# A change to a kernel

A Trainium2 kernel in Tile. Each change is traced through the code before it is run; then its result is given, and at the end why.

## The inputs

From the reference program:

~~~python
D_MODEL = 1024
BATCH = 1
SEQ = 1024
DEPTH = 1
CHUNK = 64
EPS = 1e-6
D_MIX = D_MODEL
D_S5 = D_MIX // 2
S5_GROUP = 16
S5_GROUPS = D_S5 // S5_GROUP
S5_STATE = 64
DT_MIN = 1e-3
DT_MAX = 1e-1
D_RET = D_MIX - D_S5
RET_HEADS = 8
RET_HEAD_DIM = D_RET // RET_HEADS
ROPE_BASE = 10000.0
D_IN = D_S5 + 4 * D_RET
N_GROUPS = 4
EXPERTS_PER_GROUP = 8
N_EXPERTS = N_GROUPS * EXPERTS_PER_GROUP
TOP_K = 2
D_EXPERT = 512
MOE_BLOCK = 128
kernel_name = 'hymba_s5_retention_hiermoe_block'
~~~

## The kernel

This version passes the check below. Parts that the changes do not touch are left out, as marked.

~~~python
# ... lines 1 to 5 stand in the diff
from concourse import mybir
from concourse._compat import with_exitstack
F32 = mybir.dt.float32
F32R = mybir.dt.float32r
BF = mybir.dt.bfloat16
I32 = mybir.dt.int32
U32 = mybir.dt.uint32
AF = mybir.ActivationFunctionType
ALU = mybir.AluOpType
AX = mybir.AxisListType
PSUM = bass.MemoryType.PSUM
DRAM = bass.MemoryType.DRAM
P = 128
T = 1024
D = 1024
NT = T // P
HOLD = 2
NHL = dict(hi=4, lo=3)
LOADS = (3, 2, 2, 2, 2, 2, 0)
KD = D // P
EPS = 1e-6
NG = 32
NB = 4
NE = 32
CAP = 96
NBLK = -(-T // CAP)
OOB = 1 << 20
NW = 18
FILL = (1, 1, 0)
NQ = 2, 6
EARLY = ("g", 0), ("g", 1), ("u", 1)
NE0 = len(EARLY)
QG = 1
VA = 3
# ... lines 40 to 46 stand in the diff
_CC = {}
def _consts():
    cols, off = [], 0
    def put(name, a):
        nonlocal off
        a = np.ascontiguousarray(a, dtype=np.float32).reshape(P, -1)
        _CC[name] = (off, a.shape[1])
        cols.append(a)
        off += a.shape[1]
    gam = 1.0 - 2.0 ** (-5.0 - np.arange(8, dtype=np.float64))
    s = np.arange(P, dtype=np.float64)
    put('ident', np.eye(P))
    put('tri', s[:, None] < s[None, :])
    put('sg', np.where(s < 64, -1.0, 1.0))
    put('sgn', np.where(s < 64, 1.0, -1.0))
# ... lines 62 to 64 left out
    put('cos', np.cos(ang).reshape(NT, P, half).transpose(1, 0, 2))
    put('sin', np.sin(ang).reshape(NT, P, half).transpose(1, 0, 2))
    m = (gam[None, :, None] ** (-(s[:, None, None] + 1.0))) * 0.125
    m = m * (s[None, None, :] >= s[:, None, None])
    put('mask', np.concatenate([m[:, 0::2], m[:, 1::2]], axis=1))
# ... lines 70 to 74 left out
    return np.concatenate(cols, axis=1)
_consts()
_NC = _CC['qcos'][0]
def _layout(i):
# ... lines 79 to 84 left out
    w_in = np.concatenate([w_in[:, :512][:, perm], w_in[:, 512:1024][:, qperm], w_in[:, 1024:]], axis=1)
    def pieces(w, k, f):
# ... lines 87 to 91 left out
    o['w_in'] = pieces(w_in, 2, 512)
    o['xT'] = pieces(o['xT'], 2, 512)
    o['w_glu'] = pieces(i['s5_w_glu'][0][perm][:, perm], 2, 512)
    w_out = i['w_out'][0]
    o['w_out'] = np.concatenate([w_out[:512][perm], w_out[512:]], axis=0)
    o['vecs'] = np.concatenate([i['norm1_w'][0].reshape(8, P).T, i['s5_b_glu'][0][perm].reshape(4, P).T,
                                i['norm2_w'][0].reshape(8, P).T], axis=1)
    two = lambda t: np.concatenate([t, t], axis=0)
    par = [two(i['s5_a_re'][0].T), two(i['s5_a_im'][0].T), np.broadcast_to(i['s5_log_dt'][0], (P, NG))]
    o['s5p'] = np.concatenate(par, axis=1)
    b = [i['s5_b_re'][0].transpose(1, 0, 2), i['s5_b_im'][0].transpose(1, 0, 2)]
    c = [i['s5_c_re'][0].transpose(2, 0, 1), i['s5_c_im'][0].transpose(2, 0, 1)]
    o['s5b'] = np.stack([np.concatenate(b, 0), np.concatenate(b[::-1], 0)], axis=1)
    o['s5c'] = np.stack([np.concatenate(c, 0), np.concatenate(c[::-1], 0)], axis=1)
    o['s5d'] = i['s5_d'][0].reshape(NG, 16).T
    rw = np.concatenate([i['router_group_w'][0], i['router_expert_w'][0]], axis=1)
    o['rw'] = rw.reshape(KD, P, 36).transpose(1, 0, 2)
    o['rb'] = np.concatenate([i['router_group_b'], i['router_expert_b']], axis=1)
# ... lines 110 to 112 left out
    for k, n in (('moe_w_gate', 4), ('moe_w_up', 4), ('moe_w_down', 2)):
        o[k] = pieces(i[k][0], n, 2048 // n)[:, :, 0]
    return {k: f(v) for k, v in o.items()}
def bc(ap, n, axis):
    a = ap.unsqueeze(axis)
    shape = list(a.shape)
    shape[axis] = n
    return a.to_broadcast(shape)
@with_exitstack
def hybrid_block(ctx: ExitStack, tc: tile.TileContext, a: dict, out: bass.AP, dbg=None):
    nc = tc.nc
    dbg = dbg or {}
    V, S, G, TE = nc.vector, nc.scalar, nc.gpsimd, nc.tensor
    def pool(name, bufs=1, side="left", space=None, stack=None):
        kw = dict(name=name, bufs=bufs, reuse_waits="tile")
# ... lines 128 to 133 left out
    def dscr(name, shape, dt=F32):
        return drp.tile(list(shape), dt, name=name)
# ... lines 136 to 142 left out
    h_d = dscr("h_d", (T, D))
    hn_d = dscr("hn_d", (T, D))
    cp = pool("const")
    n_g = _CC['cos'][0]
    st_c = ctx.enter_context(ExitStack())
# ... lines 148 to 158 left out
    st_p = ctx.enter_context(ExitStack())
    st_0 = ctx.enter_context(ExitStack())
    ps_mm = pool("ps_mm", bufs=3, space=PSUM, stack=st_p)
    ps_x = pool("ps_x", bufs=5, space=PSUM, stack=st_0)
    st_r = ctx.enter_context(ExitStack())
    px = pool("px", side="right", stack=st_r)
    st_m = ctx.enter_context(ExitStack())
# ... lines 166 to 179 left out
    xh, xl = zip(*([px.tile([P, KD, 512], F32R, name=f"x{c}{j}") for c in "hl"] for j in range(2)))
    rowsT = cp.tile([P, 20], F32, name="rowsT")
    nc.scalar.dma_start(rowsT, a['vecs'])
    rn1 = cp.tile([P, NT], F32, name="rn1")
# ... lines 184 to 188 left out
        S.activation(junk, src, AF.Square, accum_out=ssum)
        V.tensor_scalar(out=ssum, in0=ssum, scalar1=1.0 / n, scalar2=EPS, op0=ALU.mult, op1=ALU.add)
        G.tensor_tensor(out=r, in0=ssum, in1=half_c[0:r.shape[0], 0:1], op=ALU.pow)
    def table_step(eng, ct, stb, tt, n, fc, fs):
        lo, hi = slice(0, n), slice(n, 2 * n)
        fc, fs, t = bc(fc, n, 2), bc(fs, n, 2), tt[:, :, 0:n]
        eng.tensor_tensor(out=ct[:, :, hi], in0=ct[:, :, lo], in1=fc, op=ALU.mult)
        eng.tensor_tensor(out=t, in0=stb[:, :, lo], in1=fs, op=ALU.mult)
        eng.tensor_tensor(out=ct[:, :, hi], in0=ct[:, :, hi], in1=t, op=ALU.subtract)
        eng.tensor_tensor(out=stb[:, :, hi], in0=ct[:, :, lo], in1=fs, op=ALU.mult)
        eng.tensor_tensor(out=t, in0=stb[:, :, lo], in1=fc, op=ALU.mult)
        eng.tensor_tensor(out=stb[:, :, hi], in0=stb[:, :, hi], in1=t, op=ALU.add)
    def s5_params(p0):
# ... lines 202 to 213 left out
        G.tensor_tensor(out=ml, in0=lr, in1=dt, op=ALU.mult)
        G.tensor_tensor(out=th, in0=li, in1=dt, op=ALU.mult)
# ... lines 216 to 221 left out
        G.tensor_scalar(out=kk, in0=th, scalar1=1.0 / TWO_PI, scalar2=MAGIC, op0=ALU.mult, op1=ALU.add)
        G.tensor_scalar(out=kk, in0=kk, scalar1=MAGIC, scalar2=None, op0=ALU.subtract)
# ... lines 224 to 226 left out
        for j, c in enumerate((c1, c2, c3)):
            G.tensor_scalar(out=k2, in0=kk, scalar1=c, scalar2=None, op0=ALU.mult)
            G.tensor_tensor(out=rr, in0=th if j == 0 else rr, in1=k2, op=ALU.subtract)
        G.tensor_scalar(out=rr, in0=rr, scalar1=3.1415925, scalar2=-3.1415925, op0=ALU.min, op1=ALU.max)
        S.activation(es[:, 1, :], rr, AF.Sin)
        S.activation(kk, rr, AF.Abs)
        G.tensor_scalar(out=kk, in0=kk, scalar1=-1.0, scalar2=math.pi / 2, op0=ALU.mult, op1=ALU.add)
        S.activation(ec[:, 1, :], kk, AF.Sin)
        tmp, tmpv = sm("tmp", 4), p0.tile([P, 1, NG // 2], F32, name="sp_tmpv")
        def cmul(oc, os, ac, as_, bcs, bsn, n, eng=G):
# ... lines 237 to 239 left out
            eng.tensor_tensor(out=oc, in0=oc, in1=t, op=ALU.subtract)
# ... lines 241 to 243 left out
        for n in (1, 2, 4):
            lo, hi = slice(1, n + 1), slice(n + 1, 2 * n + 1)
            mn, cn_, sn_ = (bc(t[:, n, :], n, 1) for t in (mp, ec, es))
            G.tensor_tensor(out=mp[:, hi, :], in0=mp[:, lo, :], in1=mn, op=ALU.mult)
            cmul(ec[:, hi, :], es[:, hi, :], ec[:, lo, :], es[:, lo, :], cn_, sn_, n)
# ... lines 249 to 252 left out
        G.tensor_tensor(out=par[:, 17:25, :], in0=mp[:, 1:9, :], in1=ec[:, 1:9, :], op=ALU.mult)
        G.tensor_tensor(out=par[:, 25:33, :], in0=mp[:, 1:9, :], in1=es[:, 1:9, :], op=ALU.mult)
        for j, t in enumerate((ec, es)):
            for h in range(2):
                hp = slice(64 * h, 64 * h + 64)
                S.copy(pp[hp, j, :].rearrange("p (c j) -> p c j", j=NB),
# ... lines 259 to 279 left out
        G.tensor_tensor(out=den, in0=lr, in1=lr, op=ALU.mult)
        G.tensor_tensor(out=t1, in0=li, in1=li, op=ALU.mult)
        G.tensor_tensor(out=den, in0=den, in1=t1, op=ALU.add)
        V.reciprocal(den, den)
        G.tensor_scalar(out=am, in0=ar, scalar1=-1.0, scalar2=None, op0=ALU.add)
        G.tensor_tensor(out=t1, in0=am, in1=lr, op=ALU.mult)
        G.tensor_tensor(out=t2, in0=ai, in1=li, op=ALU.mult)
        G.tensor_tensor(out=t1, in0=t1, in1=t2, op=ALU.add)
        G.tensor_tensor(out=par[:, 33, :], in0=t1, in1=den, op=ALU.mult)
        G.tensor_tensor(out=t1, in0=ai, in1=lr, op=ALU.mult)
        G.tensor_tensor(out=t2, in0=am, in1=li, op=ALU.mult)
        G.tensor_tensor(out=t1, in0=t1, in1=t2, op=ALU.subtract)
        G.tensor_tensor(out=par[:, 34, :], in0=t1, in1=den, op=ALU.mult)
        G.tensor_scalar(out=cxs, in0=cxy[:, 0], scalar1=C('sgn')[:, 0:1], scalar2=None, op0=ALU.mult)
        G.tensor_copy(cy, cxy[:, 1])
        zsg = sm("zsg", 2)
        G.tensor_scalar(out=zsg, in0=par[:, 33:35, :], scalar1=C('sg')[:, 0:1], scalar2=None, op0=ALU.mult)
# ... lines 297 to 299 left out
        bx, by = bxy[:, 0], bxy[:, 1]
        G.tensor_tensor(out=bb, in0=bx, in1=zr, op=ALU.mult)
        G.tensor_tensor(out=bt, in0=by, in1=zis, op=ALU.mult)
        G.tensor_tensor(out=bb, in0=bb, in1=bt, op=ALU.add)
        G.tensor_tensor(out=bw, in0=by, in1=zrs, op=ALU.mult)
        G.tensor_tensor(out=bt, in0=bx, in1=zi, op=ALU.mult)
        G.tensor_tensor(out=bw, in0=bw, in1=bt, op=ALU.subtract)
    wr_in = {}
    def later(d, after=(0, 3)):
        tc.add_manual_dep(d.ins, wr_in[after].ins.name, SYNC, reason="what is needed first is loaded first")
    def w_raw(blk, c):
        raw = px.tile([P, 2, 512], F32, tag="wraw", bufs=2, name=f"wr{blk}_{c}")
        wr_in[blk, c] = nc.sync.dma_start(raw.rearrange("p k f -> p (k f)"), a['w_in'][c, blk])
        return raw
    def w_parts(blk, c):
        return tuple(px.tile([P, 2, 512], F32R, tag=t, bufs=5, name=f"{t}{blk}_{c}") for t in ("whi", "wlo"))
    def w_piece(blk, c):
        raw, (hi, lo) = w_raw(blk, c), w_parts(blk, c)
        S.copy(hi, raw)
        V.tensor_tensor(out=lo, in0=raw, in1=hi.bitcast(F32), op=ALU.subtract)
        return hi, lo
    def load_split(blk):
        return tuple(zip(*(w_piece(blk, c) for c in range(4))))
    def x_piece(hlf, c):
        raw = p0.tile([P, 2, 512], F32, tag="xt", bufs=5, name=f"xr{hlf}_{c}")
        nc.sync.dma_start(raw.rearrange("p k t -> p (k t)"), a['xT'][c, hlf])
        for j in range(2):
            x_parts(raw[:, j, :], hlf, 2 * c + j)
    def x_parts(raw, hlf, k):
        S.activation(xh[hlf][:, k, :], raw, AF.Copy, scale=rowsT[:, k:k + 1])
        V.scalar_tensor_tensor(out=xl[hlf][:, k, :], in0=raw, scalar=rowsT[:, k:k + 1],
                               in1=xh[hlf][:, k, :].bitcast(F32), op0=ALU.mult, op1=ALU.subtract)
    def first_pieces():
        xr = p0.tile([P, 2, 512], F32, tag="xt", bufs=5, name="xr0_0")
        wr = px.tile([P, 2, 512], F32, tag="wraw", bufs=2, name="wr0_0")
        hi, lo = w_parts(0, 0)
# ... lines 336 to 351 left out
        S.activation(dgs[i], ident, AF.Copy, scale=rn1[:, i:i + 1])
# ... lines 353 to 358 left out
    def u_mm(pt, ct, k, hlf, wp):
        hi, lo = wp
# ... lines 361 to 371 left out
        V.tensor_tensor(out=ut[ct][:, :, hlf * 64:(hlf + 1) * 64], in0=pt.rearrange("p (c s) -> p s c", s=8),
                        in1=rrow[:, hlf * 512:(hlf + 1) * 512].rearrange("p (c s) -> p s c", s=8), op=ALU.mult)
        if hlf == 1:
            nc.sync.dma_start(u_d[ct].rearrange("s m c -> m s c"), ut[ct])
    def u_block():
        pts = [psx(f"u{ct}_0") for ct in range(4)]
# ... lines 378 to 435 left out
    def q_tile(w, i):
        hlf, g, t = i // 4, i // 2 % 2, i % 2
        hs_ = slice(hlf * 512, (hlf + 1) * 512)
        if i % 4 == 0:
            for nm in ("qcos", "qsin"):
                qs_[nm] = pq_.tile([P, 512], F32, tag="ks", bufs=2, name=f"{nm}{hlf}")
# ... lines 442 to 460 left out
        S.activation(gs, pt, AF.Copy, scale=rn1[:, i:i + 1])
        gt = pq_.tile([P, 512], F32, tag="kt", bufs=2, name=f"gt{i}")
        S.activation(gt, gs, AF.Tanh, scale=0.5)
        V.scalar_tensor_tensor(out=gs, in0=gt, scalar=1.0, in1=gs, op0=ALU.add, op1=ALU.mult)
        G.tensor_tensor(out=gt, in0=gs, in1=rnw, op=ALU.mult)
        nc.sync.dma_start(g_d[i * P:(i + 1) * P, :], gt)
    def s5_mats(b):
        gs = slice(b * NB, (b + 1) * NB)
        def tl(tag, bufs=1, dims=(NB, P)):
# ... lines 470 to 479 left out
        V.tensor_tensor(out=v4(q), in0=it(1), in1=vec(bb), op=ALU.mult)
        V.tensor_tensor(out=v4(t), in0=it(9), in1=vec(bw), op=ALU.mult)
        G.tensor_tensor(out=q, in0=q, in1=t, op=ALU.subtract)
        wc1 = tl("wc1", 3, (NB, 9, 16))
        t = tmp("b")
        S.copy(wc1[:, :, 0, :], cxs[:, gs, :])
        V.tensor_tensor(out=wc1[:, :, 1:9, :], in0=it(17), in1=vec(cxs), op=ALU.mult)
        V.tensor_tensor(out=v4(t), in0=it(25), in1=vec(cy), op=ALU.mult)
        G.tensor_tensor(out=wc1[:, :, 1:9, :], in0=wc1[:, :, 1:9, :], in1=v4(t), op=ALU.subtract)
# ... lines 489 to 495 left out
        S.copy(kt, pl[0:16].rearrange("p (g s h) -> p g s h", s=8, h=16))
        dg = ps5.tile([16, NB, 16], F32, tag="dg", bufs=1, name=f"dg_{b}")
        G.tensor_tensor(out=dg, in0=bc(ident[0:16, 0:16], NB, 1), in1=bc(sd[:, gs], 16, 2), op=ALU.mult)
        G.tensor_tensor(out=kt[:, :, 0, :], in0=kt[:, :, 0, :], in1=dg, op=ALU.add)
# ... lines 500 to 503 left out
        S.copy(w1, pt.rearrange("p (g m) -> p g m", m=P))
        s5s[b] = dict(w1=w1, wc1=wc1)
    s5t = {}
    def s5_pack(ct):
        ps_ = slice(ct * NB, (ct + 1) * NB)
        for nm, t in (("c", cb), ("s", sb)):
            s5t[nm] = ps5.tile([P, NB, P], F32, tag="t" + nm, bufs=1, name=f"t{nm}_{ct}")
            S.copy(s5t[nm][:, :, 0:16], t[:, ps_, :])
# ... lines 512 to 514 left out
    def s5_tabs(b):
# ... lines 516 to 522 left out
        for t, s in ((cc, s5t["c"]), (ss, s5t["s"])):
            nc.sync.dma_start(t[there], s[here])
            S.copy(t[here], s[here])
        dec = ps5.tile([P, NB, P], F32, tag="dec", bufs=1, name=f"dec_{b}")
        S.copy(dec, bc(par[:, 0, gs], P, 2))
# ... lines 528 to 533 left out
    def s5_toep(ct):
        tp, kt = tps[ct % 2], s5k.pop(ct)
# ... lines 536 to 538 left out
    fl = lambda t: t.rearrange("p g c -> p (g c)")
    def t5(nm, b):
        return ps5.tile([P, NB, P], F32, tag=nm, bufs=2, name=f"{nm}_{b}")
# ... lines 542 to 544 left out
    def s5_x(b):
# ... lines 546 to 551 left out
        S.copy(fl(xs), x1)
        swap(xw, xs)
        cc, ss, inc, sgn = r['cc'], r['ss'], xw, C('sgn')[:, 0:1]
        V.tensor_tensor(out=fl(xs), in0=fl(xs), in1=fl(cc), op=ALU.mult)
        V.scalar_tensor_tensor(out=fl(xw), in0=fl(xw), scalar=sgn, in1=fl(ss), op0=ALU.mult, op1=ALU.mult)
        V.tensor_tensor(out=fl(xs), in0=fl(xs), in1=fl(xw), op=ALU.add)
        V.tensor_tensor_scan(out=fl(inc), data0=fl(r['dec']), data1=fl(xs), initial=0.0, op0=ALU.mult, op1=ALU.add)
        V.tensor_tensor(out=cc[:, :, 1:P], in0=inc[:, :, 0:P - 1], in1=cc[:, :, 1:P], op=ALU.mult)
        V.scalar_tensor_tensor(out=ss[:, :, 1:P], in0=inc[:, :, 0:P - 1], scalar=sgn, in1=ss[:, :, 1:P],
                               op0=ALU.mult, op1=ALU.mult)
        G.memset(cc[:, :, 0:1], 0.0)
    def s5_y(b):
        ct, g0 = b // 2, (b % 2) * NB
        r, u, tp = s5s.pop(b), s5u[ct][:, g0:g0 + NB], tps[ct % 2][:, g0:g0 + NB]
        py = ps_5.tile([P, 512], F32, tag="y", bufs=1, name=f"y_{b}")
# ... lines 567 to 572 left out
        S.activation(fl(yv), py, AF.Gelu_apprx_tanh)
        nc.sync.dma_start(y_d[ct, :, g0:g0 + NB, :], yv)
    vss = {}
    def v_proj(w, i):
        pt = proj(*w, i, f"v{i}")
        vss[i] = pa.tile([P, 512], F32, tag="vs", bufs=3, name=f"vs{i}")
        S.activation(vss[i], pt, AF.Copy, scale=rn1[:, i:i + 1])
    def v_front(i):
# ... lines 581 to 591 left out
        scs = [psx(f"sc{i}_{aa}") for aa in range(2)]
# ... lines 593 to 596 left out
        at = []
        for aa in range(2):
            am = pa.tile([P, 4, P], F32, tag="am", bufs=3, name=f"am{i}_{aa}")
            V.tensor_tensor(out=am.rearrange("p h t -> p (h t)"), in0=scs[aa],
                            in1=C('mask')[:, aa * 512:(aa + 1) * 512], op=ALU.mult)
            at.append(am)
        return i, qT, lk, lg, at
    def v_back(i, qT, lk, lg, at):
        b, vs = i % 2, vss.pop(i)
        po = psx(f"po{i}")
        for j in range(4):
# ... lines 608 to 610 left out
            for aa in range(2):
                h = 2 * j + aa
                TE.matmul(po[:, h * 64:(h + 1) * 64], at[aa][:, j, :], vs[:, h * 64:(h + 1) * 64],
                          start=(i == 0), stop=(i == 0 or aa == 1))
        if i < NT - 1:
# ... lines 616 to 631 left out
        V.tensor_reduce(out=mu, in_=po3, axis=AX.X, op=ALU.add)
        V.tensor_scalar_mul(out=mu, in0=mu, scalar1=1.0 / 64)
        oc = pa.tile([P, 8, 64], F32, tag="oc", bufs=2, name=f"oc{i}")
        V.tensor_tensor(out=oc, in0=po3, in1=bc(mu, 64, 2), op=ALU.subtract)
# ... lines 636 to 638 left out
        V.tensor_reduce(out=vr, in_=sq, axis=AX.X, op=ALU.add)
        ep = pa.tile([P, 8], F32, tag="ep", bufs=2, name=f"ep{i}")
        G.tensor_scalar(out=ep, in0=C('epst'), scalar1=ri2[:, i:i + 1], scalar2=None, op0=ALU.mult)
        V.scalar_tensor_tensor(out=vr, in0=vr, scalar=1.0 / 64, in1=ep, op0=ALU.mult, op1=ALU.add)
        rs = pa.tile([P, 8], F32, tag="rs", bufs=2, name=f"rs{i}")
        G.tensor_tensor(out=rs, in0=vr, in1=half_c, op=ALU.pow)
        og = pa.tile([P, 8, 64], F32, tag="og", bufs=2, name=f"og{i}")
        G.tensor_tensor(out=oc, in0=oc, in1=lg.rearrange("p (h e) -> p h e", e=64), op=ALU.mult)
        G.tensor_tensor(out=og, in0=oc, in1=bc(rs, 64, 2), op=ALU.mult)
        nc.sync.dma_start(yr_d[i * P:(i + 1) * P, :], og.rearrange("p h e -> p (h e)"))
    st_g = ctx.enter_context(ExitStack())
    def glu():
# ... lines 651 to 653 left out
        for c in range(2):
            raw = px.tile([P, 2, 512], F32, tag="wraw", bufs=2, name=f"graw{c}")
            nc.sync.dma_start(raw.rearrange("p k f -> p (k f)"), a['w_glu'][c, 0])
            S.copy(gh[:, 2 * c:2 * c + 2, :], raw)
            V.tensor_tensor(out=gl[:, 2 * c:2 * c + 2, :], in0=raw, in1=gh[:, 2 * c:2 * c + 2, :].bitcast(F32),
                            op=ALU.subtract)
        bgh = pg.tile([P, 4], F32, name="bgh")
        V.tensor_scalar_mul(out=bgh, in0=rowsT[:, 8:12], scalar1=0.5)
        yo = [pg.tile([P, P, 8], F32, name=f"yo{j}") for j in range(4)]
        for hf in range(2):
# ... lines 664 to 666 left out
            yh = pg.tile([P, 4, 512], F32R, tag="yh", bufs=2, name=f"yh{hf}")
            yl = pg.tile([P, 4, 512], F32R, tag="yl", bufs=1, name=f"yl{hf}")
            yf = yt.rearrange("p k t c -> p k (t c)")
            S.copy(yh, yf)
            V.tensor_tensor(out=yl, in0=yf, in1=yh.bitcast(F32), op=ALU.subtract)
            for j in range(4):
                pt = ps_mm.tile([P, 512], F32, tag="mm", name=f"z{hf}_{j}")
                n = 0
                js = slice(j * P, (j + 1) * P)
                for l, r in ((gh, yh), (gl, yh), (gh, yl)):
# ... lines 677 to 679 left out
                sg = pg.tile([P, 4, P], F32, tag="sg", bufs=2, name=f"sg{hf}_{j}")
                S.activation(sg.rearrange("p t c -> p (t c)"), pt, AF.Tanh, scale=0.5, bias=bgh[:, j:j + 1])
# ... lines 682 to 691 left out
    G.tensor_scalar(out=rnw, in0=rnw, scalar1=0.5, scalar2=None, op0=ALU.mult)
    st_0.close()
    st_q = ctx.enter_context(ExitStack())
    pq_ = pool("pq", side="right", stack=st_q)
    st_5 = ctx.enter_context(ExitStack())
# ... lines 697 to 703 left out
    slots = [(f, blk, i) for f, blk in blocks for i in range(NT)]
    wsp = {1: w1}
    pos = 0
    def fill(n):
        nonlocal pos
        for _ in range(n):
# ... lines 710 to 723 left out
    for b in range(NBT):
        s5_x(b)
        fill(FILL[0])
        if b > 0:
            with tc.issue_after(last_mm[0].ins):
# ... lines 729 to 745 left out
    fill(99)
    glu()
    st_g.close()
    st_q.close()
    st_c.close()
    pwc = pool("pwc")
    st_v = ctx.enter_context(ExitStack())
    pa = pool("pa", stack=st_v)
    cst_v[0] = pa.tile([P, _NC - n_a], F32, name="cst_v")
    nc.sync.dma_start(cst_v[0], a['consts'][:, n_a:_NC])
    ri2 = pa.tile([P, NT], F32, name="ri2")
    V.tensor_tensor(out=ri2, in0=rn1, in1=rn1, op=ALU.mult)
    V.reciprocal(ri2, ri2)
    Rs = [pa.tile([P, 4, P], F32, name=f"R{j}") for j in range(2)]
    for t in Rs:
# ... lines 761 to 773 stand in the diff
        hi, lo = wo[:, 0:D], wo[:, D:2 * D]
        S.copy(hi, raw)
        V.tensor_tensor(out=lo, in0=raw, in1=hi.bitcast(F32), op=ALU.subtract)
        woh.append(hi)
        wol.append(lo)
    slots_of["c"] = pwc
    w = load_split(3)
    for i in range(VA):
        v_proj(w, i)
    nxt = v_front(0)
    for i in range(NT):
        cur = nxt
        if i + 1 < NT and VF:
            nxt = v_front(i + 1)
        if i + VA < NT:
            v_proj(w, i + VA)
        v_back(*cur)
        if i + 1 < NT and not VF:
            nxt = v_front(i + 1)
        if i == WOI:
            for k in range(4):
                wo_piece(k, pws.tile([P, D], F32, tag="ws", bufs=3, name=f"woraw{k}"))
# ... lines 796 to 799 left out
    slots_of.update(b=pool("pwb"), a=pool("pwa", side="right"))
    wq, wl, nq = {}, [], [NQ[0]]
    def early(name):
        return pw0.tile([P, 2048], F32, tag="w", bufs=NE0, name=name)
    def wr_load(e, nm, half_):
        nm_ = f"w{nm}{e}_{half_}"
        t = early(nm_) if e == 0 and (nm, half_) in EARLY else slot(nm_)
        if nm == "h":
            d = nc.sync.dma_start(t.rearrange("p (k f) -> p k f", f=D),
                                  h_d[half_ * 256:half_ * 256 + 256, :].rearrange("(k p) f -> p k f", p=P))
        else:
            d = nc.sync.dma_start(t, a[dict(g='moe_w_gate', u='moe_w_up', d='moe_w_down')[nm]][e, half_])
        if len(wl) >= nq[0]:
            tc.add_manual_dep(d.ins, wl[-nq[0]].name, SYNC, reason="no more than so many loads of weights under way")
        wl.append(d.ins)
        wq[(e, nm, half_)] = t
    worder = []
    for e in range(NE):
# ... lines 818 to 821 left out
    worder += [(NE - 1, "d", 0), (NE - 1, "d", 1)]
    worder += [(NE, "h", t) for t in range(NT // 2)]
    NDONE = [0]
    def next_loads(n):
        while n > 0 and worder and (worder[0][1] != "h" or NDONE[0] >= NE - 1):
            wr_load(*worder.pop(0))
            n -= 1
        return n
    st_b = ctx.enter_context(ExitStack())
    pb = pool("pb", side="right", stack=st_b)
    st_o = ctx.enter_context(ExitStack())
    pw0 = pool("pw0")
    pst = pool("pst", stack=st_o)
    def s4(tag, bufs, name, shape=(D,), dt=F32):
# ... lines 836 to 838 left out
    for k in range(4, KD):
        wo_piece(k, s4("hn" if k % 2 else "hT", 1, f"woraw{k}"))
    rw = pb.tile([P, KD, 36], F32, name="rw")
    nc.sync.dma_start(rw, a['rw'])
    V.tensor_tensor(out=rw, in0=rw, in1=bc(rowsT[:, 12:20], 36, 2), op=ALU.mult)
    rb = pb.tile([P, 36], F32, name="rb")
    nc.sync.dma_start(rb, a['rb'].to_broadcast([P, 36]))
    n2 = pb.tile([P, D], F32, name="n2")
    nc.sync.dma_start(n2, a['norm2_w'].to_broadcast([P, D]))
# ... lines 848 to 854 left out
    small = dict(allow_small_or_imprecise_dtypes=True)
    G.iota(io32, pattern=[[1, 32]], base=0, channel_multiplier=0, **small)
    iof = pl_.tile([P, NT], F32, name="iof")
    G.iota(iof, pattern=[[P, NT]], base=-OOB, channel_multiplier=1, **small)
    ios = pl_.tile([P, CAP], F32, name="ios")
    G.iota(ios, pattern=[[1, CAP]], base=0, channel_multiplier=0, **small)
    apos = pl_.tile([P, 2 * NT], F32, name="apos")
    aexp = pl_.tile([P, 2 * NT], F32, name="aexp")
    aval = pl_.tile([P, 2 * NT, 2], F32, name="aval")
    G.tensor_copy(aval[:, :, 0].rearrange("p (i k) -> p i k", k=2), bc(iof, 2, 2))
    lacc = pl_.tile([CAP, 2, 32], F32, name="lacc")
    G.memset(lacc, 0.0)
    tok = pl_.tile([CAP, 32], I32, name="tok")
# ... lines 868 to 870 left out
    def out_front(i):
# ... lines 872 to 881 left out
        p3 = pt.rearrange("p (j t) -> p j t", t=P)
        rt = pst.tile([P, 2, 4, P], F32R, tag="rt", bufs=1, name=f"rt{i}")
        st = pst.tile([P, 2, 4, P], F32R, tag="st", bufs=1, name=f"st{i}")
        for dst, src in ((st, ysi), (rt, p3)):
            S.copy(dst[:, 0], src)
            V.tensor_tensor(out=dst[:, 1], in0=src, in1=dst[:, 0].bitcast(F32), op=ALU.subtract)
        return h, st, rt
    hn_last = []
    def out_back(i, h, st, rt):
        sl = slice(i * P, (i + 1) * P)
        pts = [ps_mm.tile([P, 512], F32, tag="mm", name=f"o{i}_{hf}") for hf in range(2)]
        order = [(k, hf) for kk in (0, 4) for hf in range(2) for k in range(kk, kk + 4)]
        if i == NT - 1:
            order.sort()
        for k, hf in order:
            m, cs = (st if k < 4 else rt)[:, :, k % 4, :], slice(hf * 512, (hf + 1) * 512)
            for n, (l, r) in enumerate(((m[:, 0], woh), (m[:, 0], wol), (m[:, 1], woh))):
                TE.matmul(pts[hf], l, r[k][:, cs], start=(k == 0 and n == 0), stop=(k == KD - 1 and n == 2))
            if k == KD - 1:
                V.tensor_tensor(out=h[:, cs], in0=pts[hf], in1=h[:, cs], op=ALU.add)
        last = i == NT - 1
        if not last:
            ins = nc.sync.dma_start(h_d[sl, :], h)
# ... lines 905 to 907 left out
        if last:
            c0, c1 = slice(0, 512), slice(512, D)
# ... lines 910 to 912 left out
            V.tensor_scalar(out=ss[:, 0:1], in0=ss[:, 0:1], scalar1=1.0 / D, scalar2=EPS, op0=ALU.mult, op1=ALU.add)
            G.tensor_tensor(out=rr, in0=ss[:, 0:1], in1=half_c[:, 0:1], op=ALU.pow)
            S.activation(hn[:, c1], h[:, c1], AF.Copy, scale=rr[:, 0:1])
            hn_last.append(G.tensor_tensor(out=hn[:, c1], in0=hn[:, c1], in1=n2[:, c1], op=ALU.mult))
            V.scalar_tensor_tensor(out=hn[:, c0], in0=h[:, c0], scalar=rr[:, 0:1], in1=n2[:, c0],
                                   op0=ALU.mult, op1=ALU.mult)
        else:
            rstd_of(h, D, ss[:, 0:1], rr, hn)
            V.scalar_tensor_tensor(out=hn, in0=h, scalar=rr[:, 0:1], in1=n2, op0=ALU.mult, op1=ALU.mult)
        d = nc.sync.dma_start(hn_d[sl, :], hn)
        if last:
            ins = d
            with tc.issue_after(d.ins):
                nc.sync.dma_start(h_d[sl, :], h)
        return h, rr, ins
    def sm_of(i):
        return lambda tag, dims, dt=F32: pb.tile([P, *dims], dt, tag="r_" + tag, bufs=2, name=f"r_{tag}{i}")
    def route_pick(i, h, rr):
        sm = sm_of(i)
        hT = s4("hT", 1, f"hT{i}", (KD, P))
        for q in range(2):
            pt = psx(f"hTp{i}_{q}")
# ... lines 935 to 937 left out
            (V.tensor_copy if q else S.copy)(hT[:, 4 * q:4 * q + 4, :], pt.rearrange("p (j t) -> p j t", t=P))
        pl = psx(f"lg{i}", "l")
        for k in range(KD):
            TE.matmul(pl[:, 0:36], hT[:, k, :], rw[:, k, :], start=(k == 0), stop=(k == KD - 1))
# ... lines 942 to 946 left out
        V.max(out=gm, in_=g8)
        V.max_index(out=gi, in_max=gm, in_values=g8)
        sc_ = sm("sc", (5,))
        gf, nm, gs, dv, ev = (sc_[:, j:j + 1] for j in range(5))
        V.tensor_copy(gf, gi[:, 0:1])
        V.tensor_scalar_mul(out=nm, in0=gm[:, 0:1], scalar1=-1.0)
        ex = sm("ex", (4,))
        S.activation(ex, g8[:, 0:4], AF.Exp, bias=nm[:, 0:1], accum_out=gs)
        mk = sm("mk", (4,))
        V.tensor_scalar(out=mk, in0=io32[:, 0:4], scalar1=gf[:, 0:1], scalar2=-1.0e30, op0=ALU.not_equal, op1=ALU.mult)
        el3 = el.rearrange("p (g e) -> p g e", e=8)
        V.tensor_tensor(out=el3, in0=el3, in1=bc(mk, 8, 2), op=ALU.add)
        em, ei = sm("em", (8,)), sm("ei", (8,), U32)
        V.max(out=em, in_=el)
        V.max_index(out=ei, in_max=em, in_values=el)
# ... lines 962 to 965 left out
        V.tensor_scalar(out=oh[:, 0, :], in0=io32, scalar1=ef[:, 0:1], scalar2=None, op0=ALU.is_equal)
        V.scalar_tensor_tensor(out=m, in0=io32, scalar=ef[:, 1:2], in1=oh[:, 0, :], op0=ALU.is_equal, op1=ALU.add)
        V.tensor_scalar(out=oh[:, 1, :], in0=io32, scalar1=ef[:, 1:2], scalar2=None, op0=ALU.is_equal)
        wv = aval[:, 2 * i:2 * i + 2, 1]
        V.tensor_tensor(out=dv, in0=em[:, 1:2], in1=em[:, 0:1], op=ALU.subtract)
        S.activation(ev, dv, AF.Exp)
        V.scalar_tensor_tensor(out=gs, in0=ev, scalar=1.0, in1=gs, op0=ALU.add, op1=ALU.mult)
# ... lines 973 to 975 left out
        for k in range(2):
            ov_ = sm(f"ov{k}", (2, 32))
            (V if i == NT - 1 else G).tensor_scalar(out=ov_[:, 0, :], in0=oh[:, k, :], scalar1=iof[:, i:i + 1], scalar2=None, op0=ALU.mult)
            G.tensor_scalar(out=ov_[:, 1, :], in0=oh[:, k, :], scalar1=wv[:, k:k + 1], scalar2=None, op0=ALU.mult)
            ovs.append(ov_)
        return i, m, oh, ovs
    def route_place(i, m, oh, ovs):
# ... lines 983 to 989 left out
        V.tensor_reduce(out=ps_, in_=ohp, axis=AX.X, op=ALU.add)
        pz, osls = psx(f"pz{i}", "l"), []
        for k in range(2):
            osl = pb.tile([P, CAP], F32, tag="r_osl", bufs=2, name=f"r_osl{k}{i}")
            V.tensor_scalar(out=osl, in0=ios, scalar1=ps_[:, k:k + 1], scalar2=None, op0=ALU.is_equal)
            osls.append(osl)
        V.tensor_tensor(out=macc, in0=macc, in1=m, op=ALU.add)
        for a_ in ((0, 1), (1, 2)) if i == NT - 1 else ((0, 2),):
            es = slice(32 * a_[0], 32 * a_[1])
            for k in range(2):
                TE.matmul(pz[0:CAP, es], osls[k], ovs[k].rearrange("p a e -> p (a e)")[:, es], start=(k == 0), stop=(k == 1))
            la = lacc[:, slice(*a_), :]
            V.tensor_tensor(out=la, in0=la, in1=pz[0:CAP, es].rearrange("p (a e) -> p a e", e=32), op=ALU.add)
            if a_ == (0, 1):
                V.tensor_scalar(out=tok, in0=lacc[:, 0, :], scalar1=float(OOB), scalar2=None, op0=ALU.add)
    nxt, hs, picks = out_front(0), [], []
    for i in range(NT):
        if hs:
            picks.append(route_pick(*hs.pop(0)))
        while len(picks) > (i < NT - 1):
            route_place(*picks.pop(0))
        h, rr, ins = out_back(i, *nxt)
        hs.append((i, h, rr))
        with tc.issue_after(ins.ins):
            if i < NT - 1:
                next_loads(LOADS[i])
# ... lines 1016 to 1036 stand in the diff
    wts = lacc[:, 1, :]
    def gather(dst, idx, src=hn_d):
        return G.indirect_dma_start(out=dst[0:CAP, :], out_offset=None, in_=src,
# ... lines 1040 to 1051 stand in the diff
        for q in range(2):
            pt = ps_t.tile([P, 512], F32, tag="t", name=f"xt{e}_{q}")
            for j in range(4):
                k = 4 * q + j
# ... lines 1056 to 1072 stand in the diff
        return pieces
    def in_proj(e, nm, xs):
        pt = ps_g.tile([P, 512], F32, tag="g", name=f"{nm}{e}")
        n = 0
        for half_ in range(2):
            for c, (hi, lo) in enumerate(take(e, nm, half_)):
                for q in range(2):
                    k = 4 * half_ + 2 * c + q
                    ws = slice(q * 512, q * 512 + 512)
                    for l, r in ((xs[0], hi), (xs[0], lo), (xs[1], hi)):
                        TE.matmul(pt[0:CAP], l[:, k, :], r[:, ws], start=(n == 0), stop=(n == 23))
                        n += 1
        return pt
    def hid_split(e, hid):
        hi, lo = hhl
        pt = ps_t.tile([P, 512], F32, tag="t", name=f"ht{e}")
        for j in range(4):
            TE.transpose(pt[:, j * CAP:(j + 1) * CAP], hid[0:CAP, j * P:(j + 1) * P], ident[0:CAP, 0:CAP])
        split_t(pt, hi, lo)
        return hi, lo
    def down_mm(e, hs):
        pts = [ps_d.tile([P, 512], F32, tag="d", name=f"dn{e}_{q}") for q in range(2)]
        for half_ in range(2):
            for c, (hi, lo) in enumerate(take(e, "d", half_)):
                k = 2 * half_ + c
                for q in range(2):
                    ws = slice(q * 512, q * 512 + 512)
                    for n, (l, r) in enumerate(((hs[0], hi), (hs[0], lo), (hs[1], hi))):
                        TE.matmul(pts[q][0:CAP], l[:, k, :], r[:, ws], start=(k == 0 and n == 0), stop=(k == 3 and n == 2))
# ... lines 1102 to 1122 stand in the diff
        G.memset(sel, 1.0)
        flat = lambda t: t.rearrange("p e m -> p (e m)")
        V.tensor_tensor(out=fl, in0=bc(cnt, NM, 2), in1=im, op=ALU.is_gt)
        more = pe.tile([P, 1], F32, name="more")
        V.tensor_reduce(out=more, in_=fl[:, :, 1], axis=AX.X, op=ALU.max)
        G.memset(fl[:, 0:NE - 1, 0:1], 0.0)
        V.tensor_scalar(out=fl[:, NE - 1:NE, 0], in0=fl[:, NE - 1:NE, 0], scalar1=more[:, 0:1], scalar2=None, op0=ALU.mult)
        V.tensor_tensor_scan(out=flat(pre), data0=flat(sel), data1=flat(fl), initial=0.0, op0=ALU.mult, op1=ALU.add)
        V.scalar_tensor_tensor(out=flat(sel), in0=flat(pre), scalar=ip[:, 0:1], in1=flat(fl),
                               op0=ALU.is_equal, op1=ALU.mult)
        nbk, nbf = pe.tile([1, 1], I32, name="nbk"), pe.tile([1, 1], F32, name="nbf")
        V.tensor_copy(nbf, flat(pre)[0:1, 32 * NM - 1:32 * NM])
        V.tensor_copy(nbk, nbf)
        ie = fl
        G.iota(ie, pattern=[[1, 32], [0, NM]], base=0, channel_multiplier=0, **small)
        for nm, src, cm in (("e", ie, cms[0]), ("m", im, cms[1])):
            c1_ = pe.tile([P, 1], F32, name="c1" + nm)
            V.tensor_tensor(out=pre, in0=sel, in1=src, op=ALU.mult)
            V.tensor_reduce(out=c1_, in_=flat(pre), axis=AX.X, op=ALU.add)
            V.tensor_copy(cm, c1_.to_broadcast([P, P]))
            ptb = ps_t.tile([P, 512], F32, tag="t", name="tb" + nm)
            TE.matmul(ptb[:, 0:32], cm, ident[:, 0:32], start=True, stop=True)
            tb = pe.tile([P, 32], F32, name="tab" + nm)
            V.tensor_copy(tb, ptb[:, 0:32])
            tabs.append(tb)
        tabi = pe.tile([1, 32], I32, name="tabi")
        V.tensor_copy(tabi, tabs[0][0:1, :])
        lasti = pe.tile([1, 32], I32, name="lasti")
        V.tensor_scalar(out=lasti, in0=io32[0:1, :], scalar1=1.0, scalar2=nbf[0:1, 0:1], op0=ALU.add, op1=ALU.is_equal)
# ... lines 1152 to 1158 stand in the diff
    first = [gather(xg[e], tok[:, e:e + 1]).ins for e in range(NX)]
    next_loads(1)
    tc.add_manual_dep(wl[-1], first[0].name, SYNC, reason="the first tokens go before")
    next_loads(HOLD - 1)
    halves = lambda t, dt: [t[:, j * D:(j + 1) * D].bitcast(dt) for j in range(2)]
    last_pair = halves(slots_of["e"].tile([P, 2048], F32, tag="w", bufs=1, name="wg0_hl"), F32R)
    pre_g = [w_split_of(0, "g", 0), w_split_of(0, "g", 1, (None, last_pair))]
    S.activation(pe.tile([P, 1], F32, tag="silw", name="silw"), half_c[:, 0:1], AF.Silu)
    rk = lambda t: t.rearrange("p (k t) -> p k t", t=P)
    xhh = [early(nm).bitcast(F32R) for nm in ("xh", "xl")]
    rows = lambda t, k: t.rearrange("p (k t) -> p k t", k=k)
    xhl = [[rows(t[:, j * KD * CAP:(j + 1) * KD * CAP], KD) for t in xhh] for j in range(2)]
    hhl = [rows(t[:, 2 * KD * CAP:(2 * KD + 4) * CAP], 4) for t in xhh]
    xs = x_split(0)
    prev = None
    for e in range(NE):
        pgate = in_proj(e, "g", xs)
        if e:
            S.activation(sil[0:CAP], pgate[0:CAP], AF.Silu)
        if prev is not None:
            hs = hid_split(*prev)
            down(prev[0], hs)
        pup = in_proj(e, "u", xs)
        if e == 0:
            yh = early("yh")
            hid, sil = yh[:, D:D + 512], yh[:, D + 512:2 * D]
            S.activation(sil[0:CAP], pgate[0:CAP], AF.Silu)
# ... lines 1186 to 1196 stand in the diff
            late = late_rows()
        prev = (e, hid)
    def final(i, t, n=P):
        junk = yh[:, D + 512:2 * D].bitcast(BF)
        ss = pe.tile([P, 1], F32, tag="ss", bufs=4, name=f"fs{i}")
        rr = pe.tile([P, 1], F32, tag="rr", bufs=4, name=f"fr{i}")
        rstd_of(t[0:n], D, ss[0:n], rr[0:n], junk[0:n])
        V.scalar_tensor_tensor(out=t[0:n], in0=t[0:n], scalar=rr[0:n, 0:1], in1=fw[0:n], op0=ALU.mult, op1=ALU.mult)
    def store(i, t):
        return nc.sync.dma_start(out[0, i * P:(i + 1) * P, :], t).ins
    hs, last_tok = hid_split(*prev), tok[:, NE - 1:NE]
    gather(hg, last_tok, h_d)
    pts = down_mm(NE - 1, hs)
    y = yh[:, 0:D]
    for q in range(2):
        qs = slice(q * 512, (q + 1) * 512)
        S.activation(y[0:CAP, qs], pts[q][0:CAP], AF.Copy, scale=wts[:, NE - 1:NE])
    G.tensor_tensor(out=hg[0:CAP], in0=hg[0:CAP], in1=y[0:CAP], op=ALU.add)
    stores = []
    for i in range(NT):
        t = wq[(NE, "h", i // 2)][:, (i % 2) * 1024:(i % 2) * 1024 + 1024]
        for q in range(2 if i >= LATE else 0):
            qs = slice(q * 512, (q + 1) * 512)
            pt = ps_g.tile([P, 512], F32, tag="g", name=f"la{i}_{q}")
            TE.matmul(pt, late[:, (i - LATE) * P:(i - LATE + 1) * P], y[0:CAP, qs], start=True, stop=True)
            V.tensor_tensor(out=t[:, qs], in0=pt, in1=t[:, qs], op=ALU.add)
        final(i, t)
        stores.append(store(i, t))
        if i == LATE - 1:
            final("g", hg, CAP)
    rows = G.indirect_dma_start(out=out[0, 0:LATE * P, :], out_offset=bass.IndirectOffsetOnAxis(ap=last_tok, axis=0),
                                in_=hg[0:CAP, :], in_offset=None, bounds_check=LATE * P - 1, oob_is_err=False)
    for d in stores[:LATE]:
        tc.add_manual_dep(rows.ins, d.name, SYNC, reason="these rows come after those stored without them")
    n_ex = nc.values_load(nbk[0:1, 0:1], min_val=0, max_val=2 * T // CAP + 2)
    SPE = [mybir.EngineType.SP]
    with tc.For_i(0, n_ex, 1) as it_:
        er = nc.values_load(tabi[0:1, bass.ds(it_, 1)], engines=SPE, min_val=0, max_val=NE - 1)
        sc = pe.tile([P, 2], F32, name="sc")
        for j in range(2):
            V.tensor_copy(sc[:, j:j + 1], tabs[j][:, bass.ds(it_, 1)])
        dpos, deq = pe.tile([P, 2 * NT], F32, name="dpos"), pe.tile([P, 2 * NT], F32, name="deq")
        V.tensor_scalar(out=dpos, in0=apos, scalar1=sc[:, 1:2], scalar2=None, op0=ALU.subtract)
        V.tensor_scalar(out=deq, in0=aexp, scalar1=sc[:, 0:1], scalar2=None, op0=ALU.is_equal)
        pl2 = ps_t.tile([P, 512], F32, tag="t", name="pl2")
        for j in range(2 * NT):
            osl = ovf[:, D + (j % 2) * CAP:D + (j % 2 + 1) * CAP]
            V.tensor_scalar(out=osl, in0=ios, scalar1=dpos[:, j:j + 1], scalar2=deq[:, j:j + 1],
                            op0=ALU.is_equal, op1=ALU.mult)
            TE.matmul(pl2[0:CAP, 0:2], osl, aval[:, j, :], start=(j == 0), stop=(j == 2 * NT - 1))
        tk, wk = pe.tile([CAP, 1], I32, name="tk"), pe.tile([CAP, 1], F32, name="wk")
        V.tensor_scalar(out=tk, in0=pl2[0:CAP, 0:1], scalar1=float(OOB), scalar2=None, op0=ALU.add)
        V.tensor_copy(wk, pl2[0:CAP, 1:2])
        gather(xg[NX - 1], tk[:, 0:1])
        xq = rk(ovf[:, 0:D])
        for q in range(2):
            pt = ps_t.tile([P, 512], F32, tag="t", name=f"xq{q}")
            for j in range(4):
                k = 4 * q + j
                TE.transpose(pt[:, j * P:(j + 1) * P], xg[NX - 1][:, k * P:(k + 1) * P], ident)
            V.tensor_copy(xq[:, 4 * q:4 * q + 4, :], pt.rearrange("p (j t) -> p j t", t=P))
        def xraw(nm, c):
            t = yh[:, 0:1024]
            nc.sync.dma_start(t.rearrange("p (o f) -> p o f", o=1),
                              a[nm][bass.ds(er, 1), c // 2, :, c % 2 * 1024:c % 2 * 1024 + 1024]
# ... lines 1262 to 1264 left out
        for nm in ("moe_w_gate", "moe_w_up"):
            pt = ps_g.tile([P, 512], F32, tag="g", name="x" + nm)
            for c in range(4):
                raw = xraw(nm, c)
                for j in range(2):
                    k = 2 * c + j
                    TE.matmul(pt, xq[:, k, :], raw[:, j * 512:(j + 1) * 512], start=(k == 0), stop=(k == 7))
            pgs.append(pt)
        sil = ovf[:, D:D + 512]
        S.activation(sil, pgs[0], AF.Silu)
        hid = yh[:, D:D + 512]
        V.tensor_tensor(out=hid, in0=pgs[1], in1=sil, op=ALU.mult)
        hq = rk(ovf[:, D + 512:2 * D])
# ... lines 1278 to 1281 left out
        pts = [ps_d.tile([P, 512], F32, tag="d", name=f"dx{q}") for q in range(2)]
        for k in range(4):
            raw = xraw("moe_w_down", k)
            for q in range(2):
                TE.matmul(pts[q], hq[:, k, :], raw[:, q * 512:q * 512 + 512], start=(k == 0), stop=(k == 3))
        y = yh[:, 0:D]
        for q in range(2):
            S.activation(y[0:CAP, q * 512:(q + 1) * 512], pts[q][0:CAP], AF.Copy, scale=wk[:, 0:1])
        scatter(y, tk[:, 0:1])
        n_fin = nc.values_load(lasti[0:1, bass.ds(it_, 1)], min_val=0, max_val=1)
        with tc.For_i(0, n_fin, 1):
            for i in range(NT):
                t = ovf[:, (i % 2) * D:(i % 2 + 1) * D]
                nc.sync.dma_start(t, h_d[i * P:(i + 1) * P, :])
                final(f"x{i}", t)
                store(i, t)
def kernel(**inputs):
    import concourse.bacc as _bacc
    from concourse.bass_utils import run_bass_kernel_spmd as _run
    nc = _bacc.Bacc("TRN2", target_bir_lowering=False, num_devices=1)
    arrays, aps = {}, {}
    for name, arr in _layout(inputs).items():
        arrays[f"in_{name}_dram"] = arr
        aps[name] = nc.dram_tensor(f"in_{name}_dram", arr.shape, mybir.dt.from_np(arr.dtype), kind="ExternalInput").ap()
    out = nc.dram_tensor("out_0_dram", (1, T, D), F32, kind="ExternalOutput").ap()
# ... lines 1307 to 1310 left out
~~~

## The check

Each version is built for the chip and then run in the instruction-level simulator with its race detector on. The run must end, and the outputs must be finite and agree with the reference within bounds. A version can fail by a data race, a semaphore race, a deadlock, NaN or inf, wrong values, a read of memory that it has not written, or a refusal by the build. The simulator fills memory that was never written with NaN and refuses most reads of bytes that still belong to an earlier tile. Tile gives a tile its slot at its first write; tiles of one tag take their slots in the order in which the code first writes them, while other ready work may be reordered; a deadlock over slots is found when the kernel is built. The race detector takes semaphore waits and drains, with what follows from them, as order. Queue order serves between TensorE's matmuls and transposes, except in the row-tile case below; on another engine it does not order a compute instruction's write after an earlier compute instruction's read, whatever the distance. It also counts as data races, when nothing orders them, two engines on one PSUM bank and 32-partition quadrant, reads included; two matmuls from different row tiles of one tiling mode into one bank and quadrant; and two Pool instructions in which different Q7 cores both read or both write the same 16 partitions, the cores being counted from each operand's start partition. A wait on an engine's compute instruction covers its earlier compute instructions. Most reads of SBUF or PSUM bytes last written under another tensor's name are refused, padding included.

## Change 1, to the kernel above

~~~diff
--- before.py
+++ after.py
@@ -1,5 +1,5 @@
 import math
-from contextlib import ExitStack
+from contextlib import ExitStack, nullcontext
 import numpy as np
 import concourse.bass as bass
 import concourse.tile as tile
@@ -40,7 +40,8 @@
 WOI = 1
 VF = 0
 LATE = 6
-NX = 2
+NX = 3
+NTAB = NE - 8
 SYNC = mybir.DependencyInfo(mybir.DependencyClass.Sync, mybir.DependencyReason.DATA)
 TWO_PI = 2.0 * math.pi
 MAGIC = 12582912.0
@@ -761,13 +762,13 @@
         V.memset(t, 0.0)
     st_w = ctx.enter_context(ExitStack())
     pws = pool("pws", stack=st_w)
-    woh, wol, slots_of, wn = [], [], {}, [0]
-    def slot(name):
-        n = wn[0]
-        wn[0] += 1
-        first_, then = "cccc" + 8 * "a" + 6 * "b", "aeaaabbbbbbccccaaa"
-        c = first_[n % NW] if n < NW + KD else then[(n - NW - KD) % len(then)]
-        return slots_of[c].tile([P, 2048], F32, tag="w", bufs=first_.count(c) or then.count(c), name=name)
+    woh, wol, slots_of = [], [], {}
+    ring = list("cccc" + 8 * "a" + 6 * "b")
+    def slot(name, stays=False):
+        c = ring.pop(0)
+        if not stays:
+            ring.append(c)
+        return slots_of[c].tile([P, 2048], F32, tag="w", bufs=dict(c=4, a=8, b=6, e=1)[c], name=name)
     def wo_piece(k, raw):
         nc.sync.dma_start(raw, a['w_out'][k * P:(k + 1) * P, :])
         wo = slot(f"wo{k}").bitcast(F32R)
@@ -1016,21 +1017,23 @@
         if i + 1 < NT:
             nxt = out_front(i + 1)
     st_o.close()
-    next_loads(NW - 1 + NE0 - len(wl) - HOLD)
-    xg2 = slot("xg")
-    xg = [xg2[:, j * D:(j + 1) * D] for j in range(NX)]
+    next_loads(NW - 2 + NE0 - len(wl) - HOLD)
+    xg2, xy = slot("xg", True), slot("xy", True)
+    xg = [xg2[:, 0:D], xg2[:, D:2 * D], xy[:, 0:D]]
     picks.append(route_pick(*hs.pop(0)))
     with tc.issue_after(hn_last[0].ins):
-        for t in xg:
+        for t in xg[0:2]:
             G.memset(t, 0.0)
     for pk in picks:
         route_place(*pk)
+    G.memset(xg[2], 0.0)
     st_b.close()
     st_p.close()
     nq[0] = NQ[1]
     st_e = ctx.enter_context(ExitStack())
     pe = pool("pe", side="right", stack=st_e)
     slots_of["e"] = pe
+    ring.insert(3, "e")
     ps_g = pool("ps_g", bufs=3, space=PSUM, stack=st_e)
     ps_d = pool("ps_d", bufs=2, space=PSUM, stack=st_e)
     ps_t = pool("ps_t", bufs=3, space=PSUM, stack=st_e)
@@ -1040,12 +1043,15 @@
                                     in_offset=bass.IndirectOffsetOnAxis(ap=idx, axis=0),
                                     bounds_check=T - 1, oob_is_err=False)
     def scatter(y, idx):
-        G.indirect_dma_start(out=h_d, out_offset=bass.IndirectOffsetOnAxis(ap=idx, axis=0),
+        return G.indirect_dma_start(out=h_d, out_offset=bass.IndirectOffsetOnAxis(ap=idx, axis=0),
                              in_=y[0:CAP, :], in_offset=None, bounds_check=T - 1, oob_is_err=False,
                              compute_op=ALU.add)
+    at = {}
+    def behind(kind):
+        return tc.issue_after(at[kind].ins) if kind in at else nullcontext()
     def split_t(pt, hi, lo):
         p3 = pt[:, 0:4 * CAP].rearrange("p (j t) -> p j t", t=CAP)
-        S.copy(hi, p3)
+        at["cast"] = S.copy(hi, p3)
         V.tensor_tensor(out=lo, in0=p3, in1=hi.bitcast(F32), op=ALU.subtract)
     def x_split(e):
         hi, lo = xhl[e % 2]
@@ -1056,17 +1062,22 @@
                 TE.transpose(pt[:, j * CAP:(j + 1) * CAP], xg[e % NX][0:CAP, k * P:(k + 1) * P], ident[0:CAP, 0:CAP])
             split_t(pt, hi[:, 4 * q:4 * q + 4, :], lo[:, 4 * q:4 * q + 4, :])
         if e + NX < NE:
-            gather(xg[e % NX], tok[:, e + NX:e + NX + 1])
+            with behind("scatter"):
+                gather(xg[e % NX], tok[:, e + NX:e + NX + 1])
         return hi, lo
     owed = [0]
     def w_split(raw, nm, pair=None):
         hi, lo = pair or [pe.tile([P, 1024], F32R, tag="w" + c, bufs=NHL[c], name=f"w{c}{nm}") for c in ("hi", "lo")]
         S.copy(hi, raw)
-        V.tensor_tensor(out=lo, in0=raw, in1=hi.bitcast(F32), op=ALU.subtract)
+        at["split"] = V.tensor_tensor(out=lo, in0=raw, in1=hi.bitcast(F32), op=ALU.subtract)
         return hi, lo
     def w_split_of(e, nm, half_, pairs=(None, None)):
         t = wq[(e, nm, half_)]
-        return [w_split(t[:, c * 1024:(c + 1) * 1024], f"{nm}{e}_{half_}{c}", pairs[c]) for c in range(2)]
+        pieces = []
+        for c in range(2):
+            with behind("copy") if (nm, half_, c) == ("u", 1, 1) else nullcontext():
+                pieces.append(w_split(t[:, c * 1024:(c + 1) * 1024], f"{nm}{e}_{half_}{c}", pairs[c]))
+        return pieces
     def take(e, nm, half_):
         pieces = pre_g[half_] if (e, nm) == (0, "g") else w_split_of(e, nm, half_)
         owed[0] = next_loads(owed[0] + 1)
@@ -1102,21 +1113,20 @@
         return pts
     def down(e, hs):
         pts = down_mm(e, hs)
-        y = yh[:, 0:D]
+        y = yh[:, 0:D] if e % 2 else xy[:, D:2 * D]
         for q in range(2):
-            S.activation(y[0:CAP, q * 512:(q + 1) * 512], pts[q][0:CAP], AF.Copy, scale=wts[:, e:e + 1])
-        scatter(y, tok[:, e:e + 1])
+            at["copy"] = S.activation(y[0:CAP, q * 512:(q + 1) * 512], pts[q][0:CAP], AF.Copy, scale=wts[:, e:e + 1])
+        at["scatter"] = scatter(y, tok[:, e:e + 1])
         NDONE[0] += 1
     tabs, NM = [], NBLK
     def tables():
         pc = ps_t.tile([P, 512], F32, tag="t", name="pc")
         TE.matmul(pc[:, 0:32], oneb, macc, start=True, stop=True)
         w = 32 * NM
-        fl, im, sel, pre = (xg[j // 2][:, (j % 2) * w:(j % 2 + 1) * w].rearrange("p (e m) -> p e m", m=NM)
-                            for j in range(4))
-        cnt = xg[1][:, 2 * w:2 * w + 32]
+        fl, im, sel, pre = (ovf[:, j * w:(j + 1) * w].rearrange("p (e m) -> p e m", m=NM) for j in range(4))
+        cnt = ovf[:, 4 * w:4 * w + 32]
         V.tensor_copy(cnt, pc[:, 0:32])
-        cms = [xg[0][:, 2 * w + j * P:2 * w + (j + 1) * P] for j in range(2)]
+        cms = [late_at[:, j * P:(j + 1) * P] for j in range(2)]
         ip = pe.tile([P, 1], F32, name="ip")
         G.iota(im, pattern=[[0, 32], [CAP, NM]], base=0, channel_multiplier=0, **small)
         G.iota(ip, pattern=[[0, 1]], base=1, channel_multiplier=1, **small)
@@ -1152,7 +1162,7 @@
         return tabi, nbk, lasti
     def late_rows():
         n = (NT - LATE) * P
-        sel = xg[1][0:CAP, 64 * NM + 32:64 * NM + 32 + n]
+        sel = late_at[0:CAP]
         G.iota(sel, pattern=[[1, n]], base=LATE * P - OOB, channel_multiplier=0, **small)
         G.tensor_scalar(out=sel, in0=sel, scalar1=lacc[:, 0, NE - 1:NE], scalar2=None, op0=ALU.is_equal)
         return sel
@@ -1186,11 +1196,11 @@
         V.tensor_tensor(out=hid[0:CAP], in0=pup[0:CAP], in1=sil[0:CAP], op=ALU.mult)
         if e + 1 < NE:
             xs = x_split(e + 1)
-        if e == NE - 2:
+        if e == NTAB:
             owed[0] = next_loads(owed[0])
-            fwh = slot("fwh")
+            fwh, ovf = slot("fwh", True), slot("ovf", True)
             fw, hg = fwh[:, 0:D], fwh[:, D:2 * D]
-            ovf = slot("ovf")
+            late_at = ovf[:, 2048 - (NT - LATE) * P:2048]
             nc.sync.dma_start(fw, a['final_norm_w'].to_broadcast([P, D]))
             G.memset(hg, 0.0)
             tabi, nbk, lasti = tables()
~~~

### Trace

1. Hunks in order.
- Import of `nullcontext`.
- `NX` 2 to 3; `NTAB = 24`.
- `slot` becomes a rotating list `ring` with `stays`; tag "w" in pools c (4), a (8), b (6), e (1).
- One early load fewer; new tile `xy`; `xg` has three views; `xg[2]` zeroed after `route_place`.
- `ring.insert(3, "e")`.
- `scatter` returns its DMA; `at` and `behind` add `issue_after` edges.
- The gather in `x_split` goes behind "scatter".
- The split of piece ("u", 1, 1) goes behind "copy".
- `y` in `down` alternates between `yh[:, 0:D]` and `xy[:, D:2D]`.
- Scratch of `tables` and `late_rows` moves from `xg` to `ovf`.
- `fwh`, `ovf` and the tables move from e = 30 to e = 24.

2. Ring up to `xg`. Calls 0 to 7 are `wo0..7` (cccc aaaa). The loads reach `len(wl) = 18 - 2 + 3 - 2 = 17`; `sum(LOADS) = 13`, so the argument is 4. Three loads are `EARLY`, so 14 take slots, calls 8 to 21: aaaa bbbbbb cccc. After 22 rotations the head is index 4: 8 a, 6 b, cccc. `xg` and `xy` each pop an a, the slots of `wo4` and `wo5`, whose last readers are in `out_back(7)`, traced before. The ring is 6 a, 6 b, cccc.

3. Old sequence as a check. The old code had 15 slot loads (calls 8 to 22, the last an a), `xg` at call 23 (a), calls 24 and 25 a, then `"aeaaabbbbbbccccaaa"`. Read from call 24 the cycle is a a a e a a a b×6 cccc a: 7 a, e at position 3. The new ring after the insert is a a a e a a a b×6 cccc: 6 a, 17 entries, e again at position 3. Pool a holds 6 rotating tiles plus two staying, 8 in all, which equals `bufs`. Slot e first holds `wg0_hl`; two `HOLD` loads precede it in both versions, and the e load is the fourth after the insert, as before.

4. Can a load wait for a slot whose release is traced later? In the steady state each `take` traces the split, then issues one load. 17 slot and early loads plus 2 gives 19 loads ahead of the first `take`. `pre_g` has already split ("g",0) and ("g",1). Live slot tiles before the first `take`: 16, in 16 slots of a, b, c. The loop that fills `worder` (lines 818 to 821) is left out. By the `take` order in the expert loop and the printed `(NE-1, "d", ·)` tail, the consumption is g0 g1 u0 u1, then g g d d u u. First `take` (g0): third a after the insert. Pool a then holds calls 8 to 11, two `HOLD` loads, `xg`, `xy`: 8 tiles, full.

5. That needs a recount against the old code, where pool a held calls 8 to 11, 22, `xg`, 24, 25: also 8, and call 26 was also an a at the first `take`. That load therefore needs the slot of call 8, which is (0,"u",0), the first load not in `EARLY`. Its split is traced at the third `take`. The load waits until then; does that split depend on the waiting load? It reads a tile already loaded, into `whi`/`wlo` slots freed by gate matmuls. The SP queue behind the waiting load carries only later loads. The e load at the second `take` waits for the gate matmuls on `last_pair`, which need no later load. No cycle forms; a load waiting on a consumer 17 tiles older only stalls prefetch.

6. e = 24. `fwh` and `ovf` pop the ring's head and stay, so the ring falls to 15. Each waits for the tile 17 and 16 loads back. Is that consumer traced later? With 19 loads ahead at the start, after n takes n + 19 loads are issued, in 17 slots once the early three are past: the oldest unconsumed tile is 19 back. So `fwh` needs the slot of a tile consumed 3 takes later and `ovf` one consumed 4 takes later: expert 25's g0, g1, then (24,"d",0), (24,"d",1). The first write of `ovf` is `V.tensor_copy(cnt, ...)` or a GpSimd `iota`. Tile grants the slot at that write and reorders other ready work, so the splits on ScalarE and VectorE can run before it. `pc` holds one of three `ps_t` banks meanwhile; `hid_split(24)` needs one and `down` uses `ps_d`. Tag "t" is first written in code order: `pc`, `tbe`, `tbm`, then `ht24`. `tbe` is written by a matmul reading `cm = late_at[...]` inside `ovf`.

7. Follow that chain. `ht24` is first written after `tbe` and `tbm`, which need `ovf`. If `ovf` needs the release of a (24,"d",·) raw tile, that needs its split only, not its matmul. The split needs `whi` (4) and `wlo` (3) slots. g0 and g1 of expert 25 give four pieces, freed by gate matmuls that need `xs`, traced before `tables`. (24,"d",0) gives two pieces and (24,"d",1) two more: four pieces live, released only by `down_mm(24)` matmuls, which read `hs` from `ht24`. `wlo` has 3 slots, so the fourth `lo` cannot be written. (24,"d",0) can be released; (24,"d",1) cannot before `ht24`.

8. Which tile does `ovf` wait on? Takes so far: 4 for e = 0, 6 each for 24 experts, n = 148. Loads issued: 167, indices 0 to 166; consumed 0 to 147. A slot call reuses the slot 17 calls back: `fwh` is position 167 and takes that of load 150, `ovf` takes that of 151. Loads 148 and 149 are expert 25's gate halves, 150 is (24,"d",0), 151 is (24,"d",1). Within a pool any free slot may serve, but in tag order `ovf` is that pool's next tile, all slots are held by tiles from 151 onward or by staying tiles, and later tiles split later still. The cycle closes: `ovf` needs raw 151 released, which needs the fourth `wlo` slot, which needs a down matmul, which needs `ht24`, which follows `tbe`, which needs `ovf`. In the old code the scratch lay in `xg`, and at e = 30 the loads had stalled on the "h" gate.

9. Remaining places. Scratch: w = 352, `cnt` ends at 1440, `late_at` starts at 1792; `cnt`, `im`, `sel`, `pre`, `cms` are each written before reading. `late` is last read before `For_i` overwrites `ovf`. `xg[2]` is zeroed before its gather. `y` in `xy` is written on 96 partitions before `scatter` reads them. The `behind` edges point to instructions traced earlier; none adds a backward edge.

10. Weighing. The slot cycle of step 8 rests on the load order inferred from the `take` order, and an offset of one load would free it. With the printed counts it holds on every schedule and would be found at build time as a deadlock. No other fault was found. The forecast is a deadlock over slots.

Verdict before the run: it deadlocks (chance of passing: 30 in 100).

### Result

The version deadlocked.

~~~text
DeadlockException: Deadlock detected!
Tile whiu25_00_8904 (needed by I-8906, InstTensorCopy from kernel.py::1071) is waiting for a slot of tag 'whi' of pool 'pe' (bufs=4); all of that tag's slots are held by whid24_00_8854, whid24_01_8858, whid24_10_8876, whid24_11_8880.
Tile wlod24_11_8881 (needed by I-8883, InstTensorTensor from kernel.py::1072) is waiting for a slot of tag 'wlo' of pool 'pe' (bufs=3); all of that tag's slots are held by wlod24_00_8855, wlod24_01_8859, wlod24_10_8877.
Tile ovf_8755 (needed by I-8760, InstTensorCopy from kernel.py::1128) is waiting for a slot of tag 'w' of pool 'pwc' (bufs=4); all of that tag's slots are held by fwh_8754, wd24_1_8316, wg28_0_8722, wu25_0_8338.
Tile wd27_0_8830 (needed by I-8831, InstDMACopy from kernel.py::812) is waiting for a slot of tag 'w' of pool 'pwa' (bufs=8); all of that tag's slots are held by wd25_1_8483, wg26_0_8388, wg26_1_8429, wu25_1_8366, wu26_0_8505, wu26_1_8533, xg_4506, xy_4507.
Tile wu28_1_8912 (needed by I-8913, InstDMACopy from kernel.py::812) is waiting for a slot of tag 'w' of pool 'pe' (bufs=1); all of that tag's slots are held by wd25_0_8451.
If the tiles on a line above must be live at the same time, raise bufs= for their tag or give some of them another tag.
  line 1317, in kernel: with tile.TileContext(nc, schedule_with_timeline_sim=True) as tc:
~~~

## Trying a fix

Step 8 found this cycle. `ovf_8755` waits in `pwc` on `wd24_1_8316`, whose split lacks the `wlo` slot for `wlod24_11_8881`; `wlod24_00_8855`, `wlod24_01_8859` and `wlod24_10_8877` hold all three until `down_mm(24)`, behind `tbe`. The tables must stand where four further takes need no new `ps_t` tile.

~~~diff
--- before.py
+++ after.py
@@ -1188,4 +1188,13 @@
         if prev is not None:
             hs = hid_split(*prev)
+            if e == NTAB:
+                owed[0] = next_loads(owed[0])
+                fwh, ovf = slot("fwh", True), slot("ovf", True)
+                fw, hg = fwh[:, 0:D], fwh[:, D:2 * D]
+                late_at = ovf[:, 2048 - (NT - LATE) * P:2048]
+                nc.sync.dma_start(fw, a['final_norm_w'].to_broadcast([P, D]))
+                G.memset(hg, 0.0)
+                tabi, nbk, lasti = tables()
+                late = late_rows()
             down(prev[0], hs)
         pup = in_proj(e, "u", xs)
@@ -1197,13 +1206,4 @@
         if e + 1 < NE:
             xs = x_split(e + 1)
-        if e == NTAB:
-            owed[0] = next_loads(owed[0])
-            fwh, ovf = slot("fwh", True), slot("ovf", True)
-            fw, hg = fwh[:, 0:D], fwh[:, D:2 * D]
-            late_at = ovf[:, 2048 - (NT - LATE) * P:2048]
-            nc.sync.dma_start(fw, a['final_norm_w'].to_broadcast([P, D]))
-            G.memset(hg, 0.0)
-            tabi, nbk, lasti = tables()
-            late = late_rows()
         prev = (e, hid)
     def final(i, t, n=P):
~~~

Between `hid_split(23)` and `down(23)` the next four takes are d, d, u, u. `fwh` and `ovf` then wait for the two up halves of expert 24. Their splits need `wlo` slots freed by down and up matmuls, whose `ht23` and `xs` tiles precede `pc`, so the cycle opens. Later loads find 15 rotating slots and wait about four takes, with no consumer behind them. A race hidden by the failed build remains the main risk. Chance of passing: 80 in 100.

The patched version passed the check.

The run confirms that the build finds no deadlock and that outputs and races pass, on the simulator and not on a chip. The patch cures the fault. It keeps the early tables, but `pc`, `tbe` and `tbm` now precede the "t" tiles of `x_split(25)`, which wait for `ovf`. "must stand where four further takes need no new `ps_t` tile" is too strong: `ovf` waits only for a split. In the failing build all four `whi` parts of the two halves had their slots, so a fourth `wlo` slot would let `wlod24_11_8881` be written and would open this cycle with the tables left in place. No run here tried that, and whether `pe` has room for it is not shown.

## Why change 1 failed

The case turns on one rule of the check: tiles of one tag are first written in the order of the code. `ht24` therefore follows "tbe", whose matmul reads `cm` inside `ovf`, and a wait of `ovf` for a split that needs `down_mm(24)` closes on itself.

Before the change the scratch of `tables()` lay in `xg`, which already had its slots, so the tables did not wait for `ovf`.

On a chip. The build stops while the instructions are being ordered, so no program exists and nothing reaches a chip.

The trace in hindsight. Steps 7 and 8 decided it, and they hold: 148 takes, 167 loads, `ovf` on (24,"d",1), the fourth `wlo` slot.

Steps 4, 5 and 8 rested on the left-out `worder` loop; the tiles held in the message settle that order as far as the deadlock needs it and remove step 10's doubt of a one-load offset. The link from "tbe" to `ht24` in step 7 rests on the check's rule and the printed order of the code, not on the message. Step 9's checks were not run on the failing version; the patched version keeps those lines, moves the calls of `tables` and `late_rows`, and passed.

To carry over. When a staying tile is taken from a ring of prefetch slots in the middle of a loop, name the tile that holds the slot it gets and follow that tile's release back through every small tag (`whi`, `wlo`, "t"). The release must not depend on work ordered after the new tile's first write.
